# A change to a kernel

A Trainium2 kernel in Tile. Each change is traced through the code before it is run; then its result is given, and at the end why.

## The inputs

From the reference program:

~~~python
D_MODEL = 1024
BATCH = 1
SEQ = 512
DEPTH = 2
HEAD_DIM = 64
N_HEADS = D_MODEL // HEAD_DIM
ATTN_WIDTH = N_HEADS * HEAD_DIM
ATTN_SCALE = HEAD_DIM ** -0.5
N_MIXERS = 4
Q_BLOCK = 128
ROW_CHUNK = 128
REL_BUCKETS = 32
REL_MAX_DIST = 2048
DILATED_PAIRS = ((128, 1), (512, 4), (2048, 16))
SB_CLIP = 60.0
NSA_KV_HEADS = 4
NSA_GROUP = N_HEADS // NSA_KV_HEADS
NSA_KV_WIDTH = NSA_KV_HEADS * HEAD_DIM
NSA_CMP_LEN = 32
NSA_CMP_STRIDE = 16
NSA_CMP_HIDDEN = 256
NSA_SEL_BLOCK = 64
NSA_TOP_N = 16
NSA_WINDOW = 512
MOBA_BLOCK = 256
MOBA_TOP_K = 3
N_EXPERTS = 16
N_GROUPS = 4
EXPERTS_PER_GROUP = N_EXPERTS // N_GROUPS
MOE_TOP_K = 2
D_EXPERT = 256
MOE_BLOCK = 256
DEEPNORM_ALPHA = (2 * DEPTH) ** 0.25
DEEPNORM_BETA = (8 * DEPTH) ** -0.25
LN_EPS = 1e-5
NEG_INF = -1e30
FORCED_SCORE = 1e9
kernel_name = 'hybrid_sparse_attn_grouped_moe_trunk'
~~~

The reference program's inputs, by name, type and shape:

~~~text
x: float32 [1, 512, 1024]
rel_table: float32 [32, 16]
router_w: float32 [1024, 16]
router_b: float32 [16]
ln1_g: float32 [2, 1024]
ln1_b: float32 [2, 1024]
ln2_g: float32 [2, 1024]
ln2_b: float32 [2, 1024]
exp_w_gate: float32 [2, 16, 1024, 256]
exp_w_up: float32 [2, 16, 1024, 256]
exp_w_down: float32 [2, 16, 256, 1024]
dil_w_in: float32 [1, 1024, 9216]
dil_w_out: float32 [1, 1024, 1024]
sb_w_in: float32 [1, 1024, 3072]
sb_w_out: float32 [1, 1024, 1024]
nsa_w_in: float32 [0, 1024, 2608]
nsa_w_out: float32 [0, 1024, 1024]
nsa_cmp_pos_k: float32 [0, 32, 64]
nsa_cmp_w1_k: float32 [0, 2048, 256]
nsa_cmp_w2_k: float32 [0, 256, 64]
nsa_cmp_pos_v: float32 [0, 32, 64]
nsa_cmp_w1_v: float32 [0, 2048, 256]
nsa_cmp_w2_v: float32 [0, 256, 64]
moba_w_in: float32 [0, 1024, 3072]
moba_w_out: float32 [0, 1024, 1024]
~~~

## The kernel

This version passes the check below.

~~~python
import math
from contextlib import ExitStack
import numpy as np
import concourse.bass as bass
import concourse.tile as tile
from concourse import mybir
from concourse._compat import with_exitstack
from concourse.masks import make_identity
F32 = mybir.dt.float32
F32R = mybir.dt.float32r
BF16 = mybir.dt.bfloat16
I32 = mybir.dt.int32
AF = mybir.ActivationFunctionType
ALU = mybir.AluOpType
AX = mybir.AxisListType
PSUM = bass.MemoryType.PSUM
DRAM = bass.MemoryType.DRAM
P = 128
T = 512
D = 1024
KT = D // P
HD = 64
H = 16
NE = 16
NG = 4
EPG = 4
FE = 256
ALPHA = 4.0 ** 0.25
EPS = 1e-5
SCALE = HD ** -0.5
NEG = 1e30
BUCKETS = 32
MAXD = 2048
W0, W1 = 383, 255
WB = 896
CAP = 96
OUTSTANDING = 2
def bucket(n):
    exact = BUCKETS // 2
    n = np.maximum(n, 0)
    lf = (np.log(np.maximum(n, 1).astype(np.float32) / np.float32(exact)).astype(np.float32)
          / np.float32(math.log(MAXD / exact)))
    large = np.minimum(exact + (lf * np.float32(BUCKETS - exact)).astype(np.int32), BUCKETS - 1)
    return np.where(n < exact, n, large)
def dist_onehot():
    m = np.zeros((BUCKETS + 1, WB), np.float32)
    col = 0
    for width, origin, dil, every in ((W0, 255, 1, 1), (W1, 127, 4, 1), (W1, 127, 4, 4)):
        steps = origin - np.arange(width)
        ok = (steps >= 0) & (steps <= 128) & (steps % every == 0)
        b = np.where(ok, bucket(steps * dil), BUCKETS)
        m[b, col + np.arange(width)] = -1.0
        col += width
    m[BUCKETS] *= -NEG
    return m
@with_exitstack
def trunk_kernel(ctx, tc, A, out):
    nc = tc.nc
    pe, dve, act, pool, sp = nc.tensor, nc.vector, nc.scalar, nc.gpsimd, nc.sync
    x = A["x"].rearrange("b s d -> (b s) d")
    out = out.rearrange("b s d -> (b s) d")
    def open_pool(stack, name, bufs=1, **kw):
        return stack.enter_context(tc.tile_pool(name=name, bufs=bufs, reuse_waits="tile", **kw))
    const = ctx.enter_context(tc.tile_pool(name="const", bufs=1))
    rawp = ctx.enter_context(tc.tile_pool(name="rawp", bufs=2))
    splp = ctx.enter_context(tc.tile_pool(name="splp", bufs=4))
    xp = ctx.enter_context(tc.tile_pool(name="xp", bufs=1))
    dram = ctx.enter_context(tc.tile_pool(name="dram", bufs=1, space=DRAM))
    psA = ctx.enter_context(tc.tile_pool(name="psA", bufs=2, space=PSUM))
    psB = ctx.enter_context(tc.tile_pool(name="psB", bufs=2, space=PSUM))
    psC = ctx.enter_context(tc.tile_pool(name="psC", bufs=2, space=PSUM))
    psD = ctx.enter_context(tc.tile_pool(name="psD", bufs=2, space=PSUM))
    def bank(pl):
        return pl.tile([P, 512], F32, name="bank")
    tt, ts, stt = dve.tensor_tensor, dve.tensor_scalar, dve.scalar_tensor_tensor
    ident = const.tile([P, P], F32, name="ident")
    make_identity(nc, ident)
    def iota(shape, name, pattern, base=0, cm=0):
        t = const.tile(shape, F32, name=name)
        pool.iota(t, pattern=pattern, base=base, channel_multiplier=cm, allow_small_or_imprecise_dtypes=True)
        return t
    slot = iota([P, CAP], "slot", [[1, CAP]])
    dif = iota([P, P], "dif", [[1, P]], cm=-1)
    token1 = iota([P, 4], "token1", [[P, 4]], base=1, cm=1)
    spare1 = iota([P, 1], "spare1", [[0, 1]], base=T + 1, cm=1)
    first = iota([P, NG], "first", [[-1, NG]], base=NG)
    lower = iota([P, EPG, EPG], "lower", [[1, EPG], [-1, EPG]])
    ts(lower, lower, 0.0, None, op0=ALU.is_gt)
    suffix = const.tile([P, P], F32R, name="suffix")
    ts(suffix, dif, 0.0, None, op0=ALU.is_le)
    ones_r = const.tile([P, P], F32R, name="ones_r")
    ts(ones_r, dif, -1000.0, None, op0=ALU.is_ge)
    before = const.tile([P, P], BF16, name="before")
    ts(before, dif, 0.0, None, op0=ALU.is_gt)
    ones_b = const.tile([P, P], BF16, name="ones_b")
    ts(ones_b, dif, -1000.0, None, op0=ALU.is_ge)
    def bcast_row(pl, name, ap1d, n):
        t = pl.tile([P, n], F32, name=name, bufs=1)
        pool.dma_start(t, bass.AP(tensor=ap1d.tensor, offset=ap1d.offset, ap=[[0, P], [1, n]]))
        return t
    def split(hi, lo, src, scale=1.0, view=lambda t: t):
        ins = act.activation(view(hi), src, AF.Copy, scale=scale).ins
        if scale == 1.0:
            tt(view(lo), src, view(hi).bitcast(F32), op=ALU.subtract)
        else:
            stt(view(lo), src, scale, view(hi).bitcast(F32), op0=ALU.mult, op1=ALU.subtract)
        return ins
    def mm3(ps, lh, ll, rh, rl, start, stop, **kw):
        pe.matmul(ps, lhsT=lh, rhs=rh, start=start, stop=False, **kw)
        pe.matmul(ps, lhsT=lh, rhs=rl, start=False, stop=False, **kw)
        pe.matmul(ps, lhsT=ll, rhs=rh, start=False, stop=stop, **kw)
    def cols(w, c0, part):
        if part == 1:
            return [w[:, c0 + 2 * D:c0 + 2 * D + 256].rearrange("(k p) c -> p k c", p=P)]
        c0 += P * (part // 2)
        return [w[:, c:c + P].rearrange("(k p) c -> p k c", p=P) for c in (c0, c0 + D)]
    def by_rows(w):
        return [w.rearrange("(k p) c -> p k c", p=P)]
    chunks = []
    w_ins = (A["dil_w_in"][0], A["sb_w_in"][0])
    w_outs = (A["dil_w_out"][0], A["sb_w_out"][0])
    for l in range(2):
        groups = ((1, 2, 0), (0,))[l]
        units = [[(cols(w_ins[l], g * 3 * D + qd * 256, part), "a", 0) for part in range(3)]
                 for qd in range(4) for g in groups]
        outs = [(by_rows(w_outs[l][c * 256:(c + 1) * 256, :]), "a", 0) for c in range(4)]
        n = len(groups)
        chunks += units[0]
        for qd in range(4):
            for i in range(n * qd + 1, min(n * qd + n + 1, len(units))):
                chunks += units[i] if i < n * qd + n or l else units[i][:2]
            if qd != 2 or l:
                chunks += outs[qd - 1:qd + 1] if qd == 3 and l == 0 else [outs[qd]]
            if l == 0 and qd < 3:
                chunks.append(units[n * qd + n][2])
        order = [(e + late, name) for e in range(NE + 1)
                 for late, name in ((0, "exp_w_gate"), (0, "exp_w_up"), (-1, "exp_w_down")) if 0 <= e + late < NE]
        for i, (e, name) in enumerate(order):
            chunks.append((by_rows(A[name][l, e]), "m", i))
    raws, splits = {}, {}
    at = {"load": 0, "split": 0, "use": 0, "after": None}
    pools = {}
    RM = (2, 4, 5, 2)
    RY = 2
    def load(i):
        if i in raws:
            return
        srcs, kind, j = chunks[i]
        pl = rawp
        if kind == "m":
            if j < RY:
                pl = pools["ry"]
            else:
                j, ring = (j - RY) % sum(RM), 0
                while j >= RM[ring]:
                    j, ring = j - RM[ring], ring + 1
                pl = pools["rm", ring] if ring else rawp
        k = srcs[0].shape[1]
        raw = pl.tile([P, 2048], F32, name="raw") if hasattr(pl, "tile") else pl[j // 2][:, j % 2]
        for part, src in enumerate(srcs):
            ins = sp.dma_start(raw.rearrange("p (k s c) -> p s k c", k=k, s=len(srcs))[:, part], src).ins
        recent = at.setdefault("recent", [])
        if kind == "m":
            for before in (at["after"], recent[-OUTSTANDING] if len(recent) >= OUTSTANDING else None):
                if before is not None:
                    tc.add_manual_dep(ins, before.name,
                                      mybir.DependencyInfo(mybir.DependencyClass.Sync, mybir.DependencyReason.DATA),
                                      reason="few loads at a time")
            recent.append(ins)
        else:
            recent.clear()
        raws[i] = (raw, k)
    def load_to(n):
        for i in range(at["load"], min(n, len(chunks))):
            load(i)
            at["load"] = i + 1
    def split_to(n):
        load_to(n)
        while at["split"] < min(n, len(chunks)):
            i = at["split"]
            _, kind, j = chunks[i]
            splits[i] = split_chunk(splp, *raws.pop(i))
            at["split"] += 1
    def weights(ahead=1):
        i = at["use"]
        n = i + 1
        while n <= i + ahead and n < len(chunks) and chunks[n][1] == chunks[i][1]:
            n += 1
        split_to(n)
        at["use"] += 1
        return splits.pop(i)
    def split_chunk(pl, raw, k):
        halves, kh = [], k // 2
        for i in range(2):
            hi = pl.tile([P, 1024], F32R, name="whi")
            lo = pl.tile([P, 1024], F32R, name="wlo")
            split(hi, lo, raw[:, i * 1024:(i + 1) * 1024])
            halves.append([t.rearrange("p (k c) -> p k c", k=kh) for t in (hi, lo)])
        def get(k, c0, c1):
            h, l = halves[k // kh]
            return h[:, k % kh, c0:c1], l[:, k % kh, c0:c1]
        return get
    def rows_to_T(hi, lo, rows, n):
        w = rows.shape[0]
        for half in range(2):
            ps = bank(psB).rearrange("p (k t) -> p k t", k=4)
            for k in range(4):
                kk = half * 4 + k
                pe.transpose(ps[:, k, :w], rows[:, kk * P:(kk + 1) * P], ident[:w, :w])
            ins = split(hi, lo, ps[:, :, :w], view=lambda t: t[:, half * 4:half * 4 + 4, n * P:n * P + w])
        return ins
    def rsqrt(y, v, tmp):
        act.activation(tmp, v, AF.Sqrt)
        dve.reciprocal(y, tmp)
        stt(tmp, y, v, y, op0=ALU.mult, op1=ALU.mult)
        ts(tmp, tmp, -0.5, 1.5, op0=ALU.mult, op1=ALU.add)
        tt(y, y, tmp, op=ALU.mult)
    def normalize(mv, r, st, g_b, b_b, share, eps=EPS):
        dve.bn_aggr(mv[:, 0:2], st)
        ts(mv[:, 2:3], mv[:, 1:2], eps, None, op0=ALU.add)
        rsqrt(mv[:, 3:4], mv[:, 2:3], mv[:, 4:5])
        stt(r, r, mv[:, 0:1], g_b, op0=ALU.subtract, op1=ALU.mult)
        if share:
            act.activation(r, r, AF.Copy, scale=mv[:, 3:4])
            pool.tensor_tensor(r, r, b_b, op=ALU.add)
        else:
            stt(r, r, mv[:, 3:4], b_b, op0=ALU.mult, op1=ALU.add)
    xTh = xp.tile([P, KT, T], F32R, name="xTh")
    xTl = xp.tile([P, KT, T], F32R, name="xTl")
    xres = xp.tile([P, 4, D], F32, name="xres")
    for n in range(4):
        if n == 2:
            load_to(1)
        sp.dma_start(xres[:, n, :], x[n * P:(n + 1) * P, :])
    for n in range(4):
        at["begun"] = rows_to_T(xTh, xTl, xres[:, n, :], n)
    rb = const.tile([P, NE], F32, name="rb")
    rwc = [const.tile([P, KT, 2 * NE], F32R, name=f"rwc{l}") for l in range(2)]
    gsum = const.tile([P, 2, 2, NE], F32, name="gsum")
    twice = const.tile([2 * NE, NE], F32, name="twice")
    tt(twice, ident[:2 * NE, :NE], ident[:2 * NE, NE:2 * NE], op=ALU.add)
    def load_router():
        tmp = xp.tile([P, 5, KT * NE], F32, name="tmp", tag="Ol")
        rw = tmp[:, 0].rearrange("p (k e) -> p k e", k=KT)
        gbs = tmp[:, 1, :4 * KT].rearrange("p (j k) -> p j k", j=4)
        sums = tmp[:, 4, :4 * NE].rearrange("p (j e) -> p j e", j=4)
        with tc.issue_after(at["begun"]):
            act.dma_start(rw, A["router_w"].rearrange("(k p) e -> p k e", p=P))
            act.dma_start(rb, bass.AP(tensor=A["router_b"].tensor, offset=A["router_b"].offset, ap=[[0, P], [1, NE]]))
            for l in range(2):
                for i, name in enumerate(("ln1_g", "ln1_b")):
                    act.dma_start(gbs[:, 2 * l + i], A[name][l].rearrange("(k p) -> p k", p=P))
        for l in range(2):
            w2 = [tmp[:, 2 + i].rearrange("p (k e) -> p k e", k=KT) for i in range(2)]
            for i in range(2):
                tt(w2[i], rw, gbs[:, 2 * l + i, :, None].to_broadcast([P, KT, NE]), op=ALU.mult)
                dve.tensor_reduce(sums[:, 2 * l + i], w2[i].rearrange("p k e -> p e k"), axis=AX.X, op=ALU.add)
            split(rwc[l][:, :, :NE], rwc[l][:, :, NE:], w2[0])
        ps = bank(psC)[:, :4 * NE]
        pe.matmul(ps, lhsT=ones_r.bitcast(F32), rhs=tmp[:, 4, :4 * NE], start=True, stop=True)
        dve.tensor_copy(gsum.rearrange("p l i e -> p (l i e)"), ps)
    def quarter():
        return [xp.tile([P, 2, T], F32R, name=f"O{s}") for s in "hl"]
    def perm(t, far):
        return t.rearrange("p (a r) -> p r a", r=4) if far else t.rearrange("p (n a) -> p n a", a=P)
    def project_T(srch, srcl, far, outs, halves=False):
        w = weights()
        def products(ps, i, hs):
            for k in range(KT):
                mm3(ps[:, hs], *w(k, i * P, (i + 1) * P), perm(srch[:, k, :], far)[:, hs],
                    perm(srcl[:, k, :], far)[:, hs], k == 0, k == KT - 1)
        pss = [bank(psA).rearrange("p (n a) -> p n a", a=P) for _ in range(2 if halves else 0)]
        for half in range(2 if halves else 0):
            for i in range(2):
                products(pss[i], i, slice(2 * half, 2 * half + 2))
        for i in range(2):
            if not halves:
                pss.append(bank(psA).rearrange("p (n a) -> p n a", a=P))
                products(pss[i], i, slice(0, 4))
            outs[i](pss[i].rearrange("p n a -> p (n a)"))
            yield
    def project_V(srch, srcl, far, Vh, Vl):
        w = weights()
        for n2 in range(2):
            ps = bank(psA).rearrange("p (j c) -> p j c", j=2)
            for j in range(2):
                n = n2 * 2 + j
                for k in range(KT):
                    mm3(ps[:, j, :], perm(srch[:, k, :], far)[:, n, :], perm(srcl[:, k, :], far)[:, n, :],
                        *w(k, 0, 256), k == 0, k == KT - 1)
            split(Vh, Vl, ps, view=lambda t: t[:, n2 * 2:n2 * 2 + 2, :])
            yield
    def interleave(a, b):
        done = 0
        for i, f in enumerate(a):
            f()
            while done < (i + 1) * len(b) // len(a):
                b[done]()
                done += 1
        for f in b[done:]:
            f()
    def steps(gen, n):
        def last():
            for _ in gen:
                pass
        return [lambda: next(gen)] * (n - 1) + [last]
    def attention0(c, xTh, xTl, project_out):
        qk = open_pool(c, "l0qk", 2)
        kz = open_pool(c, "l0kz")
        st2 = open_pool(c, "l0st", 2)
        dr2 = c.enter_context(tc.tile_pool(name="l0dr", bufs=2, space=DRAM))
        bias_d = dram.tile([H, P, WB], F32, name="bias_d")
        REP = P // H
        bsb = xp.tile([P, WB], F32, name="bsb", tag="Oh")
        with ExitStack() as c3:
            bp = open_pool(c3, "bsetup")
            oh = bp.tile([BUCKETS + 1, WB], F32, name="oh")
            act.dma_start(oh, A["dist_onehot"])
            tab = bp.tile([BUCKETS + 1, H], F32, name="tab")
            dve.memset(tab, 1.0)
            act.dma_start(tab[0:BUCKETS], A["rel_table"])
            tabx = bp.tile([BUCKETS + 1, H, REP], F32, name="tabx")
            dve.tensor_copy(tabx, tab[:, :, None].to_broadcast([BUCKETS + 1, H, REP]))
            for h in range(2):
                ps = bank(psC)
                s = slice(h * 448, (h + 1) * 448)
                pe.matmul(ps[:, :448], lhsT=tabx.rearrange("b h r -> b (h r)"), rhs=oh[:, s], start=True, stop=True)
                dve.tensor_copy(bsb[:, s], ps[:, :448])
        def write_bias(i):
            rep = P // REP
            ins = sp.dma_start(bass.AP(tensor=bias_d.tensor, offset=bias_d.offset + 2 * i * WB,
                                       ap=[[rep * WB, P], [WB, 2], [1, WB]]),
                               bsb[:, None, :].to_broadcast([P, 2, WB]))
            tc.keep_in_program_order(ins)
        sm = open_pool(c, "l0s", 2)
        KZ = []
        for i in range(2):
            ks = []
            for ct in range(2):
                kh = kz.tile([P, 2, T], F32R, name=f"kh{i}{ct}")
                kl = kz.tile([P, 2, T], F32R, name=f"kl{i}{ct}")
                for t in (kh, kl):
                    pool.memset(t[64:128, 0, :].bitcast(F32), 0.0)
                    pool.memset(t[0:64, 1, :].bitcast(F32), 0.0)
                ks.append((kh, kl))
            KZ.append(ks)
        def project(far, u):
            Q, K, V = [], KZ[u % 2], []
            def q_out(ct, ps):
                Q.append((qk.tile([P, T], F32R, name=f"Qh{ct}"), qk.tile([P, T], F32R, name=f"Ql{ct}")))
                split(*Q[ct], ps, scale=-SCALE)
            def k_out(ct, ps):
                for h in range(2):
                    s = slice(64 * h, 64 * h + 64)
                    split(*K[ct], ps[s], view=lambda t: t[s, h, :])
            def gen():
                for ct in range(2):
                    yield from project_T(xTh, xTl, far, [lambda ps: q_out(ct, ps), lambda ps: k_out(ct, ps)],
                                         u == 0 and ct == 0)
                    if ct == 0:
                        V.extend(qk.tile([P, 4, 256], F32R, name=f"V{s}") for s in "hl")
                        yield from project_V(xTh, xTl, far, *V)
            return (Q, K, V), steps(gen(), 6)
        def load_bias(qd, far):
            t = st2.tile([P, 4, 2, P], F32, name=f"bias{far}", bufs=1)
            hb = bias_d.offset + qd * 4 * P * WB + 127
            for kb in range(2):
                col = W0 + kb * W1 if far else kb * P
                sp.dma_start(t[:, :, kb, :],
                             bass.AP(tensor=bias_d.tensor, offset=hb + col, ap=[[WB - 1, P], [P * WB, 4], [1, P]]))
            return t
        def attend(far, units, bias, acc, st):
            for pr in range(2):
                vs = slice(pr * P, (pr + 1) * P)
                for b2 in range(2):
                    po = bank(psD).rearrange("p (j h q) -> p j h q", j=2, h=2)
                    for j in range(2):
                        n = b2 * 2 + j
                        qs = slice(n * P, (n + 1) * P)
                        if far:
                            kbs = [(0, units[0], n), (1, units[1], n)]
                        else:
                            kbs = [(1 - i, units[0], n - i) for i in (1, 0) if n - i >= 0]
                        b0 = kbs[0][0]
                        S = bank(psC).rearrange("p (b h k) -> p b h k", b=2, h=2)
                        if far or len(kbs) == 1:
                            for kb, (Q, K, V), kn in kbs:
                                ks = slice(kn * P, (kn + 1) * P)
                                Qh, Ql = Q[pr]
                                Kh, Kl = K[pr]
                                mm3(S[:, kb], Qh[:, qs], Ql[:, qs], Kh[:, :, ks], Kl[:, :, ks], True, True)
                        else:
                            Q, K, V = units[0]
                            Qh, Ql = Q[pr]
                            kv = [t[:, :, (n - 1) * P:(n + 1) * P].rearrange("p h (b k) -> p b h k", b=2) for t in K[pr]]
                            mm3(S, Qh[:, qs], Ql[:, qs], *kv, True, True)
                        sb = sm.tile([P, 2, 2, P], F32, name="Sb")
                        for h in range(2):
                            hh = pr * 2 + h
                            dve.tensor_tensor_reduce(out=sb[:, b0:, h, :], in0=S[:, b0:, h, :], in1=bias[:, hh, b0:, :],
                                                     op0=ALU.add, op1=ALU.min, scale=1.0, scalar=3e38,
                                                     accum_out=st[:, n, hh, 0:1])
                        for h in range(2):
                            hh = pr * 2 + h
                            act.activation(sb[:, b0:, h, :], sb[:, b0:, h, :], AF.Exp, bias=st[:, n, hh, 0:1], scale=-1.0,
                                           accum_out=st[:, n, hh, 1:2])
                        pt = bank(psB).rearrange("p (b h k) -> p b h k", b=2, h=2)
                        for kb in range(b0, 2):
                            for h in range(2):
                                pe.transpose(pt[:, kb, h, :], sb[:, kb, h, :], ident)
                        Ph = sm.tile([P, 2, 2, P], F32R, name="Ph")
                        Pl = sm.tile([P, 2, 2, P], F32R, name="Pl")
                        split(Ph, Pl, pt[:, b0:], view=lambda t: t[:, b0:])
                        for kb, (Q, K, (Vh, Vl)), kn in kbs:
                            mm3(po[:, j], Vh[:, kn, vs], Vl[:, kn, vs], Ph[:, kb], Pl[:, kb], kb == b0, kb == 1)
                    for h in range(2):
                        s = slice(64 * h, 64 * h + 64)
                        act.activation(perm(acc[s, pr, :], far)[:, 2 * b2:2 * b2 + 2, :], po[s, :, h, :], AF.Copy)
                    yield
        def merge(qd, accs, sts):
            f = st2.tile([P, 2, 4, 4], F32, name="f")
            mn = st2.tile([P, 4, 4], F32, name="mn")
            tt(mn, sts[0][:, :, :, 0], sts[1][:, :, :, 0], op=ALU.min)
            for g in range(2):
                tt(f[:, g], mn, sts[g][:, :, :, 0], op=ALU.subtract)
            act.activation(f, f, AF.Exp)
            ds = st2.tile([P, 2, 4, 4], F32, name="ds")
            for g in range(2):
                tt(ds[:, g], f[:, g], sts[g][:, :, :, 1], op=ALU.mult)
            tt(ds[:, 0], ds[:, 0], ds[:, 1], op=ALU.add)
            dve.reciprocal(ds[:, 0], ds[:, 0])
            for g in range(2):
                tt(f[:, g], f[:, g], ds[:, 0], op=ALU.mult)
            O = quarter()
            for pr in range(2):
                for g in range(2):
                    fb = st2.tile([P, 4, 2, 64], F32, name="fb")
                    pool.tensor_copy(fb, f[:, g, :, 2 * pr:2 * pr + 2][:, :, :, None].to_broadcast([P, 4, 2, 64]))
                    pf = bank(psB)
                    for n in range(4):
                        pe.transpose(pf[:, n * P:(n + 1) * P], fb[:, n].rearrange("p h d -> p (h d)"), ident)
                    tt(accs[g][:, pr, :], accs[g][:, pr, :], pf, op=ALU.mult)
                o = accs[0][:, pr, :]
                tt(o, o, accs[1][:, pr, :], op=ALU.add)
                split(*O, o, view=lambda t: t[:, pr, :])
            return O
        def far_out(st):
            sd = dr2.tile([T, 8], F32, name="sd")
            pool.dma_start(bass.AP(tensor=sd.tensor, offset=sd.offset, ap=[[32, P], [1, 32]]),
                           st.rearrange("p n h s -> p (n h s)"))
            sn = st2.tile([P, 4, 4, 2], F32, name="stn")
            pool.dma_start(sn.rearrange("p n h s -> p n (h s)"),
                           bass.AP(tensor=sd.tensor, offset=sd.offset, ap=[[8, P], [1024, 4], [1, 8]]))
            return sn
        def attention(far, qd, units):
            bias = load_bias(qd, far)
            acc = st2.tile([P, 2, T], F32, name=f"acc{far}", bufs=1)
            st = st2.tile([P, 4, 4, 2], F32, name=f"st{far}")
            return acc, st, steps(attend(far, units, bias, acc, st), 4)
        d1, s1 = project(1, 0)
        for i, f in enumerate(s1):
            f()
            if 1 <= i < 5:
                write_bias(i - 1)
        s1 = []
        for qd in range(4):
            d2, s2 = project(1, 3 * qd + 1)
            d0, s0 = project(0, 3 * qd + 2)
            for i, f in enumerate(s1 + s2[:4]):
                f()
                if qd == 0:
                    write_bias(i + 4)
            if qd == 0:
                load_router()
            facc, fst, fa = attention(1, qd, [d1, d2])
            interleave(fa, s2[4:] + s0[:2])
            fst = far_out(fst)
            for f in s0[2:4]:
                f()
            nacc, nst, na = attention(0, qd, [d0])
            interleave(na[:2], s0[4:])
            s1 = []
            if qd < 3:
                d1, s1 = project(1, 3 * qd + 3)
            else:
                prefetch()
            interleave(na[2:], s1[:4] if qd < 3 else po)
            po = project_out(qd, *merge(qd, (facc, nacc), (fst, nst)))
            if qd < 2:
                for f in po:
                    f()
            s1 = s1[4:]
    def attention1(c, xTh, xTl, project_out):
        qk = open_pool(c, "l1qk", 2)
        sm = open_pool(c, "l1s", 2)
        GR = (((3, 0), (2, 128)), ((1, 0),), ((0, 0),))
        GW = (384, 384, 512)
        where = {kb: (i, o) for i, blocks in enumerate(GR) for kb, o in blocks}
        def project(qd):
            Q, K, V = [], [], []
            def qk_out(dst, nm, scale, ps):
                dst.append(tuple(qk.tile([P, T], F32R, name=f"{nm}{s}") for s in "hl"))
                split(*dst[-1], ps, scale=scale)
            def gen():
                for ct in range(2):
                    yield from project_T(xTh, xTl, 0, [lambda ps: qk_out(Q, f"q{ct}", SCALE, ps),
                                                       lambda ps: qk_out(K, f"k{ct}", 1.0, ps)], qd == 0 and ct == 0)
                    if ct == 0:
                        V.extend(qk.tile([P, 4, 256], F32R, name=f"V{s}") for s in "hl")
                        yield from project_V(xTh, xTl, 0, *V)
            return (Q, K, V), steps(gen(), 6)
        def head(Q, K, V, pr, h, dst):
            rs = slice(64 * h, 64 * h + 64)
            (Qh, Ql), (Kh, Kl), (Vh, Vl) = Q[pr], K[pr], V
            zs, sps = [], []
            for blocks, W in zip(GR, GW):
                ps = bank(psC)
                for kb, o in blocks:
                    ks = slice(kb * P, (kb + 1) * P)
                    mm3(ps[:, o:o + T - kb * P], Kh[rs, ks], Kl[rs, ks], Qh[rs, kb * P:], Ql[rs, kb * P:], True, True)
                z = sm.tile([P, 512], F32, name="z", bufs=6)
                ts(z[:, :W], ps[:, :W], 60.0, -60.0, op0=ALU.min, op1=ALU.max)
                for kb, o in blocks:
                    pool.affine_select(out=z[:, o:o + P], in_=z[:, o:o + P], pattern=[[1, P]], base=0,
                                       channel_multiplier=-1, compare_op=ALU.is_gt, fill=-200.0)
                s = sm.tile([P, 512], F32, name="sp")
                ts(s[:, :W], z[:, :W], 40.0, None, op0=ALU.min)
                act.activation(s[:, :W], s[:, :W], AF.Exp)
                act.activation(s[:, :W], s[:, :W], AF.Ln, bias=1.0)
                tt(s[:, :W], s[:, :W], z[:, :W], op=ALU.max)
                sh = sm.tile([P, 512], F32R, name="sh", bufs=6)
                sl = sm.tile([P, 512], F32R, name="sl", bufs=6)
                split(sh, sl, s[:, :W], view=lambda t: t[:, :W])
                zs.append(z)
                sps.append((sh, sl))
                yield
            po = bank(psD)
            for i, (blocks, W) in enumerate(zip(GR, GW)):
                ps = bank(psB)
                for kb, o in blocks:
                    for src in range(kb, 4):
                        gi, so = where[src]
                        w = T - src * P
                        oo = o + (src - kb) * P
                        for j in range(2):
                            pe.matmul(ps[:, oo:oo + w], lhsT=suffix if src == kb else ones_r, rhs=sps[gi][j][:, so:so + w],
                                      start=src == kb and j == 0, stop=src == 3 and j == 1, skip_group_check=True)
                z = zs[i]
                tt(z[:, :W], z[:, :W], ps[:, :W], op=ALU.subtract)
                act.activation(z[:, :W], z[:, :W], AF.Exp)
                ah = sm.tile([P, 512], F32R, name="ah")
                al = sm.tile([P, 512], F32R, name="al")
                split(ah, al, z[:, :W], view=lambda t: t[:, :W])
                for kb, o in blocks:
                    w = T - kb * P
                    vs = slice(pr * P, (pr + 1) * P)
                    lh = (Vh[:, kb, vs], Vl[:, kb, vs])
                    rh = (ah[:, o:o + w], al[:, o:o + w])
                    for j, (a, b) in enumerate(((0, 0), (0, 1), (1, 0))):
                        pe.matmul(po[:, kb * P:], lhsT=lh[a], rhs=rh[b], start=kb == 3 and j == 0,
                                  stop=kb == 0 and j == 2, skip_group_check=True)
                yield
            split(*dst, po[rs], view=lambda t: t[rs, pr, :])
        data, ss = project(0)
        po = []
        for f in ss:
            f()
        for qd in range(4):
            O = quarter()
            hs = [steps(head(*data, pr, h, O), 6) for pr in range(2) for h in range(2)]
            order = hs[0][:3]
            for i in range(4):
                for j in range(3):
                    order += hs[i][3 + j:4 + j] + (hs[i + 1][j:j + 1] if i < 3 else [])
            data, ss = project(qd + 1) if qd < 3 else (None, [])
            interleave(order, ss if qd < 3 else po)
            if qd == 2:
                prefetch()
            po = project_out(qd, *O)
            if qd < 2:
                for f in po:
                    f()
    def out_product(n, Oh, Ol, w, add):
        for half in range(2):
            ps = bank(psA)
            for k in range(2):
                mm3(ps, Oh[:, k, n * P:(n + 1) * P], Ol[:, k, n * P:(n + 1) * P],
                    *w(k, half * 512, half * 512 + 512), k == 0, k == 1)
            add(half * 512, ps)
    def prefetch():
        pools["rm", 1] = [xp.tile([P, 2, 2048], F32, name=f"rm{s}", tag=f"xT{s}") for s in "hl"]
        while chunks[at["load"]][1] != "m":
            load_to(at["load"] + 1)
        for i in range(RM[0] + RM[1]):
            load(at["load"] + RY + i)
    def route(c, l, x1, last, kp):
        pl = open_pool(c, f"op{l}")
        rt = Router(c, l, kp)
        g_b = bcast_row(pl, "g_b", A["ln1_g"][l], D)
        b_b = bcast_row(pl, "b_b", A["ln1_b"][l], D)
        x1_d = dram.tile([T, D], F32, name=f"x1_d{l}")
        x2_d = dram.tile([T + P, D], F32, name=f"x2_d{l}")
        for n in range(4):
            st = pl.tile([P, 2, 6], F32, name="ln_st", bufs=2)
            def add(c0, ps):
                xs = x1[:, n, c0:c0 + 512]
                tt(xs, xs, ps, op=ALU.add)
                dve.bn_stats(st[:, c0 // 512, :], xs)
            out_product(n, *last, add)
            rt.logits(n, x1[:, n, :])
            normalize(rt.mv[:, n], x1[:, n, :], st, g_b, b_b, n < 3)
            sp.dma_start(x1_d[n * P:(n + 1) * P, :], x1[:, n, :])
            sp.dma_start(x2_d[n * P:(n + 1) * P, :], x1[:, n, :])
            if n == 0:
                sp.dma_start(x2_d[T:T + P, :], x1[:, n, :])
        rt.finish()
        return x1_d, x2_d, rt
    class Router:
        def __init__(self, c, l, kp):
            self.kp, self.rp = kp, open_pool(c, f"rp{l}")
            self.rwc, self.gsum = rwc[l], gsum[:, l]
            self.mv = kp.tile([P, 4, 6], F32, name="mv")
            self.lg = bank(psD)[:, :4 * NE].rearrange("p (n e) -> p n e", n=4)
            self.sc = kp.tile([P, 4, NE], F32, name="sc")
            self.sel = kp.tile([P, 4, 2, NE], F32, name="sel")
            self.sels = kp.tile([P, 4, 2, NE], F32R, name="sels")
            self.posc = kp.tile([P, 4, 2], F32, name="posc")
        def logits(self, n, x1):
            Xh = self.rp.tile([P, KT, P], F32R, name="rXh", bufs=2)
            Xl = self.rp.tile([P, KT, P], F32R, name="rXl", bufs=2)
            rows_to_T(Xh, Xl, x1, 0)
            ps = bank(psC)[:2 * NE, :P]
            for k in range(KT):
                pe.matmul(ps, lhsT=self.rwc[:, k, :], rhs=Xh[:, k, :], start=k == 0, stop=False)
                pe.matmul(ps, lhsT=self.rwc[:, k, :], rhs=Xl[:, k, :], start=False, stop=k == KT - 1)
            parts = self.rp.tile([2 * NE, P], F32, name="parts")
            dve.tensor_copy(parts, ps)
            pe.matmul(self.lg[:, n], lhsT=parts, rhs=twice, start=True, stop=True)
        def choose(self):
            kp, rp = self.kp, self.rp
            G4 = 4 * NG
            full = [P, 4, NE]
            off = rp.tile(full, F32, name="off", tag="pairs")
            lg = rp.tile(full, F32, name="lg", tag="rank")
            tt(off, self.gsum[:, 0:1].to_broadcast(full), self.mv[:, :, 0:1].to_broadcast(full), op=ALU.mult)
            tt(off, off, self.mv[:, :, 3:4].to_broadcast(full), op=ALU.mult)
            tt(off, self.gsum[:, 1:2].to_broadcast(full), off, op=ALU.subtract)
            tt(lg, self.lg, self.mv[:, :, 3:4].to_broadcast(full), op=ALU.mult)
            tt(lg, lg, off, op=ALU.add)
            act.activation(self.sc, lg, AF.Sigmoid)
            bs = rp.tile([P, G4, EPG], F32, name="bs")
            tt(bs.rearrange("p (n g) e -> p n (g e)", n=4), self.sc, rb[:, None, :].to_broadcast([P, 4, NE]), op=ALU.add)
            pairs = rp.tile([P, G4, 6], F32, name="pairs")
            tt(pairs[:, :, 0:3], bs[:, :, 0:3], bs[:, :, 1:4], op=ALU.add)
            tt(pairs[:, :, 3:4], bs[:, :, 0:1], bs[:, :, 3:4], op=ALU.add)
            tt(pairs[:, :, 4:6], bs[:, :, 0:2], bs[:, :, 2:4], op=ALU.add)
            gs = rp.tile([P, 4, NG], F32, name="gs")
            bg = rp.tile([P, 4, NG], F32, name="bg")
            top = rp.tile([P, 4, 1], F32, name="top")
            dve.tensor_reduce(gs.rearrange("p n g -> p (n g)"), pairs, axis=AX.X, op=ALU.max)
            dve.tensor_reduce(top[:, :, 0], gs, axis=AX.X, op=ALU.max)
            tt(bg, gs, top.to_broadcast([P, 4, NG]), op=ALU.is_ge)
            tt(bg, bg, first[:, None, :].to_broadcast([P, 4, NG]), op=ALU.mult)
            dve.tensor_reduce(top[:, :, 0], bg, axis=AX.X, op=ALU.max)
            tt(bg, bg, top.to_broadcast([P, 4, NG]), op=ALU.is_equal)
            full = [P, G4, EPG, EPG]
            mine = bs[:, :, :, None].to_broadcast(full)
            other = bs[:, :, None, :].to_broadcast(full)
            gt = rp.tile(full, F32, name="gt")
            eq = rp.tile(full, F32, name="eq")
            tt(eq, other, mine, op=ALU.is_equal)
            tt(gt, other, mine, op=ALU.is_gt)
            tt(eq, eq, lower[:, None].to_broadcast(full), op=ALU.mult)
            tt(gt, gt, eq, op=ALU.add)
            rank = rp.tile([P, 4, NG, EPG], F32, name="rank")
            dve.tensor_reduce(rank.rearrange("p n g e -> p (n g) e"), gt, axis=AX.X, op=ALU.add)
            bgb = bg[:, :, :, None].to_broadcast([P, 4, NG, EPG])
            for c in range(2):
                stt(self.sel[:, :, c].rearrange("p n (g e) -> p n g e", g=NG), rank, float(c), bgb,
                    op0=ALU.is_equal, op1=ALU.mult)
            oh = kp.tile([P, 4, NE], BF16, name="oh")
            tt(oh, self.sel[:, :, 0], self.sel[:, :, 1], op=ALU.add)
            pp = bank(psC)[:, :5 * NE].rearrange("p (n e) -> p n e", n=5)
            pe.matmul(pp[:, 0:4], lhsT=before, rhs=oh, start=True, stop=False, skip_group_check=True)
            for m in range(4):
                pe.matmul(pp[:, m + 1:], lhsT=ones_b, rhs=oh[:, m:m + 1].to_broadcast([P, 4 - m, NE]), start=False,
                          stop=m == 3, skip_group_check=True)
            tt(self.sels, self.sel, token1[:, :, None, None].to_broadcast([P, 4, 2, NE]), op=ALU.mult)
            pos = rp.tile([P, 4, 2, NE], F32, name="pos")
            tt(pos, self.sel, pp[:, 0:4][:, :, None, :].to_broadcast([P, 4, 2, NE]), op=ALU.mult)
            dve.tensor_reduce(self.posc, pos, axis=AX.X, op=ALU.add)
            return pp[:, 4]
        def slots(self, off):
            kp = self.kp
            ps = bank(psC)[:CAP, :NE]
            self.ph = []
            for n in range(4):
                for c in range(2):
                    ph = kp.tile([P, CAP], F32R, name=f"ph{n}{c}")
                    if off:
                        ts(ph, slot, float(off), self.posc[:, n, c:c + 1], op0=ALU.add, op1=ALU.is_equal)
                    else:
                        ts(ph, slot, self.posc[:, n, c:c + 1], None, op0=ALU.is_equal)
                    pe.matmul(ps, lhsT=ph, rhs=self.sels[:, n, c], start=n + c == 0, stop=n + c == 4)
                    self.ph.append(ph)
            rd = kp.tile([CAP, NE], I32, name=f"rd{off}")
            wr = kp.tile([CAP, NE], I32, name=f"wr{off}")
            spare = kp.tile([CAP, NE], F32, name="spare")
            self.last = ts(rd, ps, -1.0, 0.0, op0=ALU.add, op1=ALU.max)
            ts(spare, ps, 0.0, spare1[:CAP], op0=ALU.is_equal, op1=ALU.mult)
            stt(wr, ps, -1.0, spare, op0=ALU.add, op1=ALU.add)
            return rd, wr
        def slot_gates(self, off):
            ps = bank(psC)[:CAP, :NE]
            for i, ph in enumerate(self.ph):
                pe.matmul(ps, lhsT=ph.bitcast(F32), rhs=self.selg[:, i // 2, i % 2], start=i == 0, stop=i == 7)
            g = self.kp.tile([CAP, NE], F32, name=f"gate{off}")
            dve.tensor_copy(g, ps)
            return g
        def finish(self):
            counts = self.choose()
            self.rd, self.wr = self.slots(0)
            mx = self.kp.tile([P, 1], F32, name="mx")
            dve.tensor_reduce(mx, counts, axis=AX.X, op=ALU.max)
            self.most = self.kp.tile([P, 1], I32, name="most")
            dve.tensor_copy(self.most, mx)
        def gating(self):
            kp = self.kp
            self.selg = kp.tile([P, 4, 2, NE], F32, name="selg")
            gs = kp.tile([P, 4, 2], F32, name="gsum")
            tt(self.selg, self.sel, self.sc[:, :, None, :].to_broadcast([P, 4, 2, NE]), op=ALU.mult)
            dve.tensor_reduce(gs[:, :, 0], self.selg.rearrange("p n c e -> p n (c e)"), axis=AX.X, op=ALU.add)
            dve.reciprocal(gs[:, :, 1], gs[:, :, 0])
            ts(gs[:, :, 1], gs[:, :, 1], 1.0 / ALPHA, None, op0=ALU.mult)
            tt(self.selg.rearrange("p n c e -> p n (c e)"), self.selg.rearrange("p n c e -> p n (c e)"),
               gs[:, :, 1:2].to_broadcast([P, 4, 2 * NE]), op=ALU.mult)
            self.gate = self.slot_gates(0)
    def gather(dst, src_d, col):
        return pool.indirect_dma_start(out=dst, out_offset=None, in_=src_d[:, :],
                                in_offset=bass.IndirectOffsetOnAxis(ap=col, axis=0))
    def expert_up(mp, Xh, Xl, wg, wu):
        gu = bank(psA)[:CAP].rearrange("p (i f) -> p i f", i=2)
        for i, wx in enumerate((wg, wu)):
            wx = wx()
            for k in range(KT):
                mm3(gu[:, i], Xh[:, k, :], Xl[:, k, :], *wx(k, 0, FE), k == 0, k == KT - 1)
        sg = mp.tile([CAP, FE], F32, name="sg")
        act.activation(sg, gu[:, 0], AF.Silu)
        hs = mp.tile([CAP, FE], F32, name="hs")
        tt(hs, sg, gu[:, 1], op=ALU.mult)
        return hs
    def expert_down(mp, hs, Y, wd, gate, x2_d, row):
        pt = bank(psC)[:, :2 * CAP].rearrange("p (k t) -> p k t", k=2)
        for k in range(2):
            pe.transpose(pt[:, k, :], hs[:, k * P:(k + 1) * P], ident[:CAP, :CAP])
        hh = mp.tile([P, 2, CAP], F32R, name="hh")
        hl = mp.tile([P, 2, CAP], F32R, name="hl")
        split(hh, hl, pt)
        wd = wd()
        for c in range(2):
            ps = bank(psD)[:CAP]
            for k in range(2):
                mm3(ps, hh[:, k, :], hl[:, k, :], *wd(k, c * 512, (c + 1) * 512), k == 0, k == 1)
            act.activation(Y[:, c * 512:(c + 1) * 512], ps, AF.Copy, scale=gate)
        pool.indirect_dma_start(out=x2_d[:, :], out_offset=bass.IndirectOffsetOnAxis(ap=row, axis=0),
                                in_=Y, in_offset=None, compute_op=ALU.add)
    def overflow(l, x1_d, x2_d, rt, X, Y, XX):
        with ExitStack() as c:
            mp = open_pool(c, f"ov{l}", 2)
            blocks = []
            for off in range(CAP, T, CAP):
                rd, wr = rt.slots(off)
                blocks.append((rd, wr, rt.slot_gates(off)))
            with tc.For_i(0, NE, 1) as e:
                for rows in blocks:
                    def w(name):
                        src = A[name][l, bass.ds(e, 1)].rearrange("o (k p) c -> p (o k) c", p=P)
                        raw = mp.tile([P, 2048], F32, name="raw", bufs=1)
                        sp.dma_start(raw.rearrange("p (k c) -> p k c", k=src.shape[1]), src)
                        return split_chunk(mp, raw, src.shape[1])
                    cols = []
                    for t in rows:
                        cols.append(mp.tile([CAP, 1], t.dtype, name=f"ovcol{len(cols)}"))
                        dve.tensor_copy(cols[-1], t[:, bass.ds(e, 1)])
                    rd, wr, gate = cols
                    gather(X, x1_d, rd)
                    Xh, Xl = XX[:, 1, 0], XX[:, 1, 1]
                    rows_to_T(Xh, Xl, X, 0)
                    hs = expert_up(mp, Xh, Xl, lambda: w("exp_w_gate"), lambda: w("exp_w_up"))
                    expert_down(mp, hs, Y, lambda: w("exp_w_down"), gate, x2_d, wr)
    def post(l, x1, last, done):
        with ExitStack() as c:
            cr = c.enter_context(ExitStack())
            kp = open_pool(c, f"kp{l}")
            g_b = bcast_row(kp, "g2_b", A["ln2_g"][l], D)
            b_b = bcast_row(kp, "b2_b", A["ln2_b"][l], D)
            Y = kp.tile([P, 4, D], F32, name="Y")
            pools["ry"] = [Y.rearrange("p (a b) d -> p a (b d)", b=2)]
            Y = Y[:CAP]
            pools["rm", 2] = open_pool(cr, f"rm{l}", RM[2], side="right")
            load_to(at["load"] + RY + sum(RM[:3]))
            with ExitStack() as c2:
                x1_d, x2_d, rt = route(c2, l, x1, last, kp)
            if STOP == f"x1{l}":
                sp.dma_start(out.rearrange("(n p) d -> p n d", p=P), x1)
                return
            pools["rm", 3] = [xp.tile([P, 2, 2048], F32, name="rmx", tag="xres")]
            xy = open_pool(c, f"xy{l}")
            XX = xy.tile([P, 2, 2, KT, CAP], F32R, name="XX")
            X = xy.tile([CAP, 2, D], F32, name="X")
            X = [X[:, 0], X[:, 1]] + [xp.tile([CAP, D], F32, name=f"X{s}", tag=f"O{s}") for s in "hl"]
            gathers = [gather(X[e], x1_d, rt.rd[:, e:e + 1]) for e in range(4)]
            at["after"] = gathers[1].ins
            load_to(at["load"] + RM[3])
            at["after"] = None
            rt.gating()
            with tc.issue_after(rt.last.ins):
                split_to(at["use"] + 2)
            with ExitStack() as c2:
                mp = open_pool(c2, f"mp{l}", 2)
                h = None
                for e in range(NE + 2):
                    b = e % 2
                    if e < NE:
                        if e >= 4:
                            gather(X[e % 4], x1_d, rt.rd[:, e:e + 1])
                        rows_to_T(XX[:, b, 0], XX[:, b, 1], X[e % 4], 0)
                    h_last = h
                    if 1 <= e <= NE:
                        h = expert_up(mp, XX[:, 1 - b, 0], XX[:, 1 - b, 1], weights, weights)
                    if e >= 2:
                        expert_down(mp, h_last, Y[:, e % 4], weights, rt.gate[:, e - 2:e - 1], x2_d, rt.wr[:, e - 2:e - 1])
            cr.close()
            load_to(at["load"] + 2)
            rv = nc.values_load(rt.most[0:1, 0:1], min_val=0, max_val=T)
            with tc.If(rv > CAP):
                overflow(l, x1_d, x2_d, rt, X[1], Y[:, 1], XX)
            with ExitStack() as c2:
                cp = open_pool(c2, f"cp{l}", 2)
                if l == 0:
                    split_to(at["use"] + 1)
                xres = xp.tile([P, 4, D], F32, name="xres")
                for n in range(4):
                    r = xres[:, n, :]
                    sp.dma_start(r, x2_d[n * P:(n + 1) * P, :])
                    st = cp.tile([P, 2, 6], F32, name="ln_st")
                    for half in range(2):
                        dve.bn_stats(st[:, half, :], r[:, half * 512:half * 512 + 512])
                    normalize(cp.tile([P, 6], F32, name="ln_mv"), r, st, g_b, b_b, False, EPS / ALPHA ** 2)
                    done(n, r)
        return xres
    def layer(l, attend, xTs, xres, done):
        last = []
        def project_out(qd, Oh, Ol):
            if qd == 3:
                last.extend((Oh, Ol, weights()))
                return []
            def gen():
                w = weights()
                for n in range(4):
                    def add(c0, ps):
                        xs = xres[:, n, c0:c0 + 512]
                        stt(xs, xs, 1.0 if qd else ALPHA, ps, op0=ALU.mult, op1=ALU.add)
                    out_product(n, Oh, Ol, w, add)
                    yield
            return steps(gen(), 4)
        with ExitStack() as c:
            attend(c, *xTs, project_out)
        return post(l, xres, last, done)
    STOP = A.get("stop")
    nxt = []
    def done0(n, r):
        if STOP == "x2":
            sp.dma_start(out[n * P:(n + 1) * P, :], r)
            return
        if not nxt:
            nxt.extend(xp.tile([P, KT, T], F32R, name=f"xT{s}") for s in "hl")
        rows_to_T(*nxt, r, n)
    xres = layer(0, attention0, (xTh, xTl), xres, done0)
    if STOP in ("x10", "x2"):
        return
    tc.keep_in_program_order(act.preload_act_table_set("natural_log_exp_and_others"))
    layer(1, attention1, nxt, xres, lambda n, r: sp.dma_start(out[n * P:(n + 1) * P, :], r))
_INS = ["x", "rel_table", "router_w", "router_b", "ln1_g", "ln1_b", "ln2_g", "ln2_b", "exp_w_gate", "exp_w_up",
        "exp_w_down", "dil_w_in", "dil_w_out", "sb_w_in", "sb_w_out"]
def kernel(**inputs):
    import concourse.bacc as bacc
    from concourse.bass_utils import run_bass_kernel_spmd
    nc = bacc.Bacc("TRN2", target_bir_lowering=False, num_devices=1)
    arrays = {name: np.ascontiguousarray(inputs[name]) for name in _INS}
    arrays["dist_onehot"] = dist_onehot()
    A = {name: nc.dram_tensor(name, a.shape, mybir.dt.from_np(a.dtype), kind="ExternalInput").ap()
         for name, a in arrays.items()}
    out = nc.dram_tensor("out", (1, T, D), F32, kind="ExternalOutput").ap()
    with tile.TileContext(nc, schedule_with_timeline_sim=True) as tc:
        trunk_kernel(tc, A, out)
    r = run_bass_kernel_spmd(nc, [arrays], core_ids=[0])
    return r.results[0]["out"]
~~~

## The check

Each version is built for the chip and then run in the instruction-level simulator with its race detector on. The run must end, and the outputs must be finite and agree with the reference within bounds. A version can fail by a data race, a semaphore race, a deadlock, NaN or inf, wrong values, a read of memory that it has not written, or a refusal by the build. The simulator fills memory that was never written with NaN and refuses most reads of bytes that still belong to an earlier tile. Tile gives a tile its slot at its first write; tiles of one tag take their slots in the order in which the code first writes them, while other ready work may be reordered; a deadlock over slots is found when the kernel is built.

## Change 1, to the kernel above

~~~diff
--- before.py
+++ after.py
@@ -232,8 +232,12 @@
         if n == 2:
             load_to(1)
         sp.dma_start(xres[:, n, :], x[n * P:(n + 1) * P, :])
+    rest = []
     for n in range(4):
-        at["begun"] = rows_to_T(xTh, xTl, xres[:, n, :], n)
+        if n < 2:
+            at["begun"] = rows_to_T(xTh, xTl, xres[:, n, :], n)
+        else:
+            rest.append(lambda n=n: rows_to_T(xTh, xTl, xres[:, n, :], n))
     rb = const.tile([P, NE], F32, name="rb")
     rwc = [const.tile([P, KT, 2 * NE], F32R, name=f"rwc{l}") for l in range(2)]
     gsum = const.tile([P, 2, 2, NE], F32, name="gsum")
@@ -265,18 +269,23 @@
         return t.rearrange("p (a r) -> p r a", r=4) if far else t.rearrange("p (n a) -> p n a", a=P)
     def project_T(srch, srcl, far, outs, halves=False):
         w = weights()
-        def products(ps, i, hs):
-            for k in range(KT):
-                mm3(ps[:, hs], *w(k, i * P, (i + 1) * P), perm(srch[:, k, :], far)[:, hs],
-                    perm(srcl[:, k, :], far)[:, hs], k == 0, k == KT - 1)
+        def products(ps, i, part, ks=range(KT)):
+            for k in ks:
+                mm3(ps[part], *w(k, i * P, (i + 1) * P), perm(srch[:, k, :], far)[part], perm(srcl[:, k, :], far)[part],
+                    k == 0, k == KT - 1)
         pss = [bank(psA).rearrange("p (n a) -> p n a", a=P) for _ in range(2 if halves else 0)]
         for half in range(2 if halves else 0):
-            for i in range(2):
-                products(pss[i], i, slice(2 * half, 2 * half + 2))
+            part = (slice(None),) * 2 + (slice(64 * half, 64 * half + 64),) if far else \
+                (slice(None), slice(2 * half, 2 * half + 2))
+            for kh in range(0, KT, KT // 2):
+                for i in range(2):
+                    products(pss[i], i, part, range(kh, kh + KT // 2))
+            while rest:
+                rest.pop(0)()
         for i in range(2):
             if not halves:
                 pss.append(bank(psA).rearrange("p (n a) -> p n a", a=P))
-                products(pss[i], i, slice(0, 4))
+                products(pss[i], i, (slice(None),) * 3)
             outs[i](pss[i].rearrange("p n a -> p (n a)"))
             yield
     def project_V(srch, srcl, far, Vh, Vl):
@@ -875,7 +884,10 @@
             return
         if not nxt:
             nxt.extend(xp.tile([P, KT, T], F32R, name=f"xT{s}") for s in "hl")
-        rows_to_T(*nxt, r, n)
+        if n < 2:
+            rows_to_T(*nxt, r, n)
+        else:
+            rest.append(lambda: rows_to_T(*nxt, r, n))
     xres = layer(0, attention0, (xTh, xTl), xres, done0)
     if STOP in ("x10", "x2"):
         return
~~~

### Trace

1. The hunks in order.
 - The initial transposes run for n = 0 and 1; those for n = 2 and 3 go into a new Python list `rest`. Buffers: `xTh`, `xTl`, `xres`, two psB banks each, and `at["begun"]`.
 - `project_T`: `products` takes a tuple `part` and a range of k. The halves loop selects `a` 0..63 and 64..127 for far, or `n` pairs for near. It alternates the two psA banks every four k and empties `rest` after each half. The non-halves call passes three full slices.
 - `done0`: transposes for n = 2 and 3 of the layer 0 result are deferred into the same `rest`. Buffers: `nxt` (tags xTh, xTl) and the new `xres`.

2. Does half 0 in layer 0 read a column not yet written? The first unit is `project(1, 0)`, so far = 1 and `perm` is "p (a r) -> p r a" with r = 4. Token t = 4a + r. Half 0 has a = 0..63 and r = 0..3, so tokens 0..255. Rows n = 0 writes columns 0..127 and n = 1 writes 128..255 of all eight k (`half * 4:half * 4 + 4` for half 0 and 1). Tokens 252..255 come from a = 63, inside n = 1. Half 1 has a = 64..127, tokens 256..511, exactly n = 2 and 3. The old slice over r would have touched all tokens; the new slice over `a` does not.

3. Are the deferred writes traced before half 1? `while rest: rest.pop(0)()` sits inside the half loop after both kh trips. Half 0 ends, n = 2 and n = 3 run, half 1 starts; after half 1 the list is empty. The list is filled before `layer(0, ...)` is called, and `lambda n=n` binds 2 and 3. Dependencies follow traced accesses, so half 1's matmuls wait for the ScalarE write of `hi` and the VectorE write of `lo`.

4. Does anyone else read columns 256..511 earlier? The first step of `s1` is the first `next` on this generator, with `u == 0 and ct == 0` making halves true. `project_V` and ct = 1 follow it. `write_bias` starts at i = 1 and reads `bsb`. Setup in `attention0` (one-hot matmuls, memsets of K) does not read xTh. Closed.

5. Slice precedence: `(slice(None),) * 2 + (slice(...),) if far else (...)` parses as the sum when far is true and the two-tuple otherwise. For far, `ps[part]` is [128, 4, 64] and the moving operand is [128, 4, 64] with steps 1 and 4. For near both are [128, 2, 128]. The non-halves case gives [128, 4, 128] on both. Each moving operand is at most 512 elements, and each output stays in one 2 KiB bank. In the far case the output runs are 64 fp32 with step 1, starting at multiples of 128 elements.

6. Accumulation, by hand for half 0. kh = 0: bank 0 k 0..3 with start at k = 0, then bank 1 k 0..3 with start at k = 0. kh = 4: bank 0 k 4..7 with stop at 7, then bank 1 likewise. Does the start in bank 1 clear bank 0's bits? The Trainium skill's PSUM page limits `first_mm` to the bank holding the output, so two open groups in different banks are independent. That holds here.

7. Half 1, k = 0: start clears the bits of the whole bank, including half 0's columns 128r + 0..63. Are those partial sums still accumulating? Their last matmul, k = 7, was issued before the half ended, and TensorE matmuls complete in program order by the skill's TensorE page. Only bits are cleared, not data. The next matmuls name columns 128r + 64..127 alone, so half 0's sums stay. The first matmul of mm3 overwrites its columns and sets their bits; the other two add. Total products per column: 8 k × 3, each once.

8. Token order in the result: `pss[i].rearrange("p n a -> p (n a)")` reads 512 columns, r-major. Half 0 fills a < 64 and half 1 fills a ≥ 64 for every r, so all 512 are written before `outs[i]`.

9. PSUM slots: both psA banks are held while `rest` runs. `rows_to_T` takes `bank(psB)`, four banks in turn for the two deferred rows, two slots. Each is released by its own split, which needs no psA bank. Could this form a cycle? The splits need only transposes, which need `xres` and `ident`; the x loads for n = 2, 3 depend on nothing in the projection. No cycle appears.

10. Weight slots: splp has four slots per tag and a chunk takes two of whi and two of wlo. `weights()` splits at most the present and the next chunk. `w` is held over both halves as before, and the deferred transposes take nothing from splp.

11. Router setup: `at["begun"]` is now the ScalarE instruction of n = 1. `tc.issue_after(at["begun"])` needs an earlier instruction on ScalarE; n = 1's qualifies.

12. Layer boundary. `done0(n, r)` is a new call for each n, so the lambda's `n` and `r` are 2 and 3 with their own slices. `nxt` is filled at n = 0 and so is non-empty when passed to `layer(1, ...)`. `attention1` unpacks the same two tiles that the lambdas write.

13. Is `r` still intact when read? It belongs to `xres` in xp, outside the closed cp, kp and xy pools. The in-place update of `xres` lies in layer 1's `project_out`, called after `for f in ss: f()`, so the deferred reads precede it in the trace and hold it back. The next tile of tag xres, `rmx`, comes later, in post. The deferred code also uses psB and `ident`, both open.

14. Layer 1 half 0: far = 0, n = 0 and 1, tokens 0..255, written by the immediate calls. Half 1 takes n = 2, 3 after the pops. `halves` is true by `qd == 0 and ct == 0` in its first step. `rest` was emptied in layer 0, so it holds two entries now.

15. The table preload now precedes the deferred Copy activations. Does Copy need another set? The skill's ScalarE page has copy in every set. The Sqrt activations of `normalize` for n = 2, 3 are still traced before the preload.

16. Forecast: no fault stands. The riskiest new access is half 0's strided read of the xT tiles before rows 256..511 exist. It is closed by `slice(64 * half, 64 * half + 64)` on `a`, which confines half 0 to tokens 0..255, with `rest.pop(0)()` ahead of half 1. The version should pass.

Verdict before the run: it passes the check (chance of passing: 93 in 100).

### Result

The version passed the check.

## Why change 1 passed

A near version read memory that it had not written, or went out of bounds:

~~~text
RuntimeError: Attempt to read data for sbuf tensor xTh_107 (id: 17) accessed memory that's partially uninitialized
~~~

From that version to this one:

~~~diff
--- before.py
+++ after.py
@@ -270,13 +270,15 @@
     def project_T(srch, srcl, far, outs, halves=False):
         w = weights()
-        def products(ps, i, hs, ks=range(KT)):
+        def products(ps, i, part, ks=range(KT)):
             for k in ks:
-                mm3(ps[:, hs], *w(k, i * P, (i + 1) * P), perm(srch[:, k, :], far)[:, hs],
-                    perm(srcl[:, k, :], far)[:, hs], k == 0, k == KT - 1)
+                mm3(ps[part], *w(k, i * P, (i + 1) * P), perm(srch[:, k, :], far)[part], perm(srcl[:, k, :], far)[part],
+                    k == 0, k == KT - 1)
         pss = [bank(psA).rearrange("p (n a) -> p n a", a=P) for _ in range(2 if halves else 0)]
         for half in range(2 if halves else 0):
+            part = (slice(None),) * 2 + (slice(64 * half, 64 * half + 64),) if far else \
+                (slice(None), slice(2 * half, 2 * half + 2))
             for kh in range(0, KT, KT // 2):
                 for i in range(2):
-                    products(pss[i], i, slice(2 * half, 2 * half + 2), range(kh, kh + KT // 2))
+                    products(pss[i], i, part, range(kh, kh + KT // 2))
             while rest:
                 rest.pop(0)()
@@ -284,5 +286,5 @@
             if not halves:
                 pss.append(bank(psA).rearrange("p (n a) -> p n a", a=P))
-                products(pss[i], i, slice(0, 4))
+                products(pss[i], i, (slice(None),) * 3)
             outs[i](pss[i].rearrange("p n a -> p (n a)"))
             yield
~~~

The place that could most easily break is half 0 of the first far projection in layer 0. It is traced before `rest.pop(0)()`, when only rows n = 0 and n = 1 have written tokens 0..255 of `xTh` and `xTl`. With far = 1, `perm` gives "p r a", and token = 4a + r. The passing version cuts `a` with `slice(64 * half, 64 * half + 64)`, so half 0 reads tokens 0..255. Half 1 reads 256..511 after the pops.

The near version used `slice(2 * half, 2 * half + 2)` on dim 1, which for far is r. Half 0 then read r = 0 and 1 for all 128 values of a: tokens 0, 1, 4, 5 up to 508, 509. Of these 256 columns, the 128 with a ≥ 64 had no writer yet. The message names `xTh_107` as "partially uninitialized"; the reader is likely one of the first `mm3` matmuls with `perm(srch[:, k, :], far)` as moving operand. The deciding rule comes from the code and the message: a traced read takes its data from writers traced before it, and the check refuses most reads of unwritten bytes.

The new output pattern is also sound. Half 1's start clears bits but not data (PSUM page), and half 0's sums are already complete.

The trace in hindsight. The forecast was right, decided by step 2 with step 3. Step 2 is false where it says the old slice "would have touched all tokens": half 0 would have touched 256 of 512, spread up to token 509, 128 of them unwritten. Step 5 is false in "starting at multiples of 128 elements": that holds for half 0, while half 1's runs start at 128r + 64, as step 7 has it. Neither changes the finding. The pass settles at the build the doubt on psA and psB slots, and in the simulator the doubts on unwritten columns and the layer 1 deferral; a chip run is not run.

To carry over. When a producer is deferred between two halves of a consumer, map each half's slice through every rearranged view back to the stored columns, and check that the first half names only columns written by producers traced before it.
